# A change to a kernel

A Trainium2 kernel in Tile for eight cores. Each change is traced through the code before it is run; then its result is given, and at the end why.

## The inputs

From the reference program:

~~~python
D_MODEL = 2048
BATCH = 1
SEQ = 256
DEPTH = 1
CHUNK = 64
D_MIX = D_MODEL
GMLP_HEADS = 8
GMLP_HEAD_DIM = 128
GMLP_WIDTH = GMLP_HEADS * GMLP_HEAD_DIM
GMLP_BLOCK = 128
MLA_HEADS = 8
MLA_NOPE = 128
MLA_ROPE = 64
MLA_QK = MLA_NOPE + MLA_ROPE
MLA_V = 128
MLA_WIDTH = MLA_HEADS * MLA_V
MLA_Q_RANK = 512
MLA_KV_RANK = 256
ROPE_THETA = 10000.0
Q_BLOCK = 128
PEER_HEADS = 8
PEER_N_KEYS = 128
PEER_N_EXPERTS = PEER_N_KEYS * PEER_N_KEYS
PEER_D_KEY = 256
PEER_D_HALF = PEER_D_KEY // 2
PEER_TOPK = 16
PEER_TOKEN_BLOCK = 128
RMS_EPS = 1e-6
IN_COLS = 2 * GMLP_WIDTH + MLA_Q_RANK + MLA_KV_RANK + MLA_ROPE
SPLIT_POINTS = (2 * GMLP_WIDTH, 2 * GMLP_WIDTH + MLA_Q_RANK, 2 * GMLP_WIDTH + MLA_Q_RANK + MLA_KV_RANK)
kernel_name = "hybrid_gmlp_mla_peer_block"
_drawn_inputs = setup_float32
def setup_float32(seed: int = 0) -> dict:
    key = jax.random.key(0)
    ks = jax.random.split(key, 18)
    f32 = jnp.float32
    nrm = lambda k, shape, scale: jax.random.normal(k, shape, f32) * scale
    gain = lambda k, n: 1.0 + 0.05 * jax.random.normal(k, (DEPTH, n), f32)
    return {
        "x": nrm(ks[0], (BATCH, SEQ, D_MODEL), 1.0),
        "norm_mix_g": gain(ks[1], D_MODEL),
        "w_in": nrm(ks[2], (DEPTH, D_MODEL, IN_COLS), D_MODEL ** -0.5),
        "gmlp_vnorm_g": gain(ks[3], GMLP_WIDTH),
        "gmlp_ws": nrm(ks[4], (DEPTH, GMLP_HEADS, GMLP_BLOCK, GMLP_BLOCK), GMLP_BLOCK ** -0.5),
        "gmlp_bs": 1.0 + nrm(ks[5], (DEPTH, GMLP_HEADS, GMLP_BLOCK), 0.1),
        "mla_qnorm_g": gain(ks[6], MLA_Q_RANK),
        "mla_w_uq": nrm(ks[7], (DEPTH, MLA_Q_RANK, MLA_HEADS * MLA_QK), MLA_Q_RANK ** -0.5),
        "mla_kvnorm_g": gain(ks[8], MLA_KV_RANK),
        "mla_w_ukv": nrm(ks[9], (DEPTH, MLA_KV_RANK, MLA_HEADS * (MLA_NOPE + MLA_V)), MLA_KV_RANK ** -0.5),
        "mla_qk_q_g": gain(ks[10], MLA_QK),
        "mla_qk_k_g": gain(ks[11], MLA_QK),
        "w_out": nrm(ks[12], (DEPTH, D_MIX, D_MODEL), D_MIX ** -0.5),
        "norm_ffn_g": gain(ks[13], D_MODEL),
        "peer_w_q": nrm(ks[14], (DEPTH, D_MODEL, PEER_HEADS * PEER_D_KEY), D_MODEL ** -0.5),
        "peer_subkeys": nrm(ks[15], (DEPTH, PEER_HEADS, 2, PEER_N_KEYS, PEER_D_HALF), PEER_D_HALF ** -0.5),
        "peer_u": nrm(ks[16], (DEPTH, PEER_N_EXPERTS, D_MODEL), D_MODEL ** -0.5),
        "peer_v": nrm(ks[17], (DEPTH, PEER_N_EXPERTS, D_MODEL), PEER_HEADS ** -0.5),
    }
def setup_float32(seed=0):
    import zlib
    import numpy as np
    out = dict(_drawn_inputs(seed))
    spreads = {}
    factors = {'mla_qnorm_g': 4.453,
     'mla_kvnorm_g': 4.081,
     'mla_qk_q_g': 4.693,
     'mla_qk_k_g': 4.761,
     'gmlp_vnorm_g': 8.0,
     'gmlp_bs': 3.117,
     'norm_ffn_g': 3.927}
    for name, (base, spread) in spreads.items():
        noise = np.random.default_rng([zlib.crc32(name.encode()), seed]).standard_normal(out[name].shape)
        drawn = base * np.exp(spread * noise) if base else spread * noise
        out[name] = __import__('jax').numpy.asarray(drawn.astype(out[name].dtype))
    for name, factor in factors.items():
        out[name] = (out[name] * factor).astype(out[name].dtype)
    return out
def setup_inputs():
    return {k: jnp.asarray(v).astype(jnp.bfloat16) for k, v in setup_float32(0).items()}
~~~

## The kernel

This version passes the check below. Parts that the changes do not touch are left out, as marked.

~~~python
import numpy as np
import ml_dtypes
import concourse.bass as bass
from concourse import mybir
AL = mybir.AluOpType
AF = mybir.ActivationFunctionType
AX = mybir.AxisListType
BF = mybir.dt.bfloat16
F32 = mybir.dt.float32
U32 = mybir.dt.uint32
C8 = ("core_a", "core_b", "hbm")
EPS = 1e-6
_bf16 = ml_dtypes.bfloat16
def input_shard_spec():
    return {
        "w_out": (None, None, C8),
        "peer_w_q": (None, None, C8),
        "mla_w_uq": (None, None, C8),
        "mla_w_ukv": (None, None, C8),
        "gmlp_ws": (None, C8, None, None),
        "gmlp_bs": (None, C8, None),
        "gmlp_vnorm_g": (None, C8),
# ... lines 23 to 33 left out
    for tt in range(2):
# ... lines 35 to 44 left out
def kernel(tc, ins, outs):
    nc = tc.nc
    out = outs[0]
    mm = nc.tensor.matmul
    tr = nc.tensor.transpose
    V, S, G, Q = nc.vector, nc.scalar, nc.gpsimd, nc.sync
    ET = mybir.EngineType
    import contextlib
    with contextlib.ExitStack() as es:
        P = es.enter_context(tc.sbuf_pool(name="sb", bufs=1))
        PT = es.enter_context(tc.psum_pool(name="pt", bufs=2))
        PP = es.enter_context(tc.psum_pool(name="pp", bufs=4))
        es.enter_context(nc.allow_non_contiguous_dma("small gains"))
        VR = es.enter_context(tc.sbuf_pool(name="vr", bufs=1))
        UR = es.enter_context(tc.sbuf_pool(name="ur", bufs=1))
        top = [36 * 1024, 28 * 1024, 20 * 1024, 0]
        def sb(shape, dt, name, **k):
            return P.tile(shape, dt, name=name, **k)
        def va(shape, dt, name, off=None):
            n = int(np.prod(shape[1:])) * (4 if dt in (F32, U32) else 2)
            n = (n + 31) // 32 * 32
            if off is None:
                z = int(name in ("pr", "prb", "x2T", "sq", "PTs", "qkT")) or 2 * int(name in ("qkR", "krr", "t1", "t2", "qkb")) or 3 * int(name in ("ctb", "stb", "u1", "uT", "krs", "t3", "t4", "bsB", "vm", "gB"))
                off = top[z]
                top[z] += n
                assert top[0] <= 56 * 1024 and top[1] <= 36 * 1024 and top[2] <= 28 * 1024 and top[3] <= 8192, (name, top)
            return VR.tile(shape, dt, name=name, offset=off)
        def ur(shape, dt, name, slot):
            return UR.tile(shape, dt, name=name, offset=slot * 4096)
        def pt():
            return PT.tile([128, 1024], BF, name="ptt", tag="ptt")
        def pp():
            return PP.tile([128, 512], F32, name="ppt", tag="ppt")
        def ppb():
            return PP.tile([128, 1024], BF, name="ppb", tag="ppt")
        def pu():
            return PT.tile([128, 512], F32, name="put", tag="put")
        def after(inst, prev):
            tc.add_manual_dep(
                inst.ins, prev.ins.name,
                mybir.DependencyInfo(mybir.DependencyClass.Sync, mybir.DependencyReason.DATA), reason="load order",
            )
        identF = sb([128, 128], F32, "identF")
# ... lines 88 to 91 left out
        ident = sb([128, 128], BF, "ident")
# ... lines 93 to 111 left out
        ioC = sb([128, 128, 16], BF, "ioC")
        def rpow(dst, src, n):
            G.tensor_tensor(out=dst, in0=src, in1=mhalf[0 : src.shape[0], 0:n], op=AL.pow)
        T = [sb([128, 8, 256], BF, f"T{i}") for i in range(3)]
        T3 = [sb([128, 8, 128], BF, f"T3{i}") for i in range(2)]
        stC = sb([8, 256], F32, "stC")
        stV = sb([8, 256], F32, "stV")
        x2A = [sb([128, 8, 256], BF, f"x2A{m}") for m in range(2)]
        st2A = sb([8, 256], F32, "st2A")
        R4 = [sb([128, 48], BF, f"R4_{i}") for i in range(2)]
        cAll, mixA, mixB = T[0], T[1], T[2]
        Gr = [T[0], T[1]]
        shared = [*T, *T3, stC, stV, *x2A, st2A, *R4]
        cc = es.enter_context(
            tc.collective(replica_groups=[list(range(8))], shared_outs=[t[:] for t in shared], sems=24)
        )
        sems = list(cc.sems)
        es.enter_context(tc.manual_schedule())
        def bcast(dst, src, **pat):
            s = sems.pop(0)
            inc = cc.remote_dma_broadcast_einops(dst, src, remote_sem=s, **pat)
            cc.wait_inc(s, inc, acquire=[dst])
        x_sb = va([128, 2, 2048], BF, "x_sb", 0)
        xin = ins["x"]
        for tt in range(2):
            Q.dma_start(out=x_sb[:, tt, :], in_=xin[0, tt * 128 : tt * 128 + 128, :])
        gmix = va([128, 16], BF, "gmix")
        S.dma_start(out=gmix[:], in_=ins["norm_mix_g"][0, :].rearrange("(p k) -> p k", k=16))
        S.dma_start(out=grow[0:4, :], in_=ins["mla_qnorm_g"][0, :].rearrange("(k p) -> k p", p=128))
        S.dma_start(out=grow[4:6, :], in_=ins["mla_kvnorm_g"][0, :].rearrange("(k p) -> k p", p=128))
        S.dma_start(out=grow[6:8, 0:64], in_=ins["mla_kvnorm_g"][0, 192:256].partition_broadcast(2))
# ... lines 143 to 145 left out
        def wcols(off):
            return w_in[0, :, bass.ds(off, 128)].rearrange("(p k) c -> p k c", k=16)
# ... lines 148 to 150 left out
        Q.dma_start(out=win[:, 0:8, 256:384], in_=wc[:, 0:8, :])
        Q.dma_start(out=win[:, 8:16, 256:384], in_=wc[:, 8:16, :])
# ... lines 153 to 155 left out
        Q.dma_start(out=oh8[:], in_=eye8[:, bass.ds(pid, 1)])
        Q.dma_start(out=win[:, :, 128:256], in_=wcols(1024 + pid * 128))
        wuq = va([128, 4, 192], BF, "wuq")
        Q.dma_start(out=wuq[:], in_=ins["mla_w_uq"][0, :, :].rearrange("(k p) c -> p k c", p=128))
        wukv = va([128, 2, 256], BF, "wukv")
        Q.dma_start(out=wukv[:], in_=ins["mla_w_ukv"][0, :, :].rearrange("(k p) c -> p k c", p=128))
        cst = va([128, 260], F32, "cst")
        ctab = nc.inline_tensor(_consts(), name="ctab")
        Q.dma_start(out=cst[:], in_=ctab[:])
        brow = va([1, 2, 128], BF, "brow")
        Q.dma_start(out=brow[:, 0, :], in_=ins["gmlp_vnorm_g"][0:1, :])
        Q.dma_start(out=brow[:, 1, :], in_=ins["gmlp_bs"][0, 0:1, :])
        grw = va([1, 2, 192], BF, "grw")
        Q.dma_start(out=grw[:, 0, :], in_=ins["mla_qk_q_g"][0:1, :])
        Q.dma_start(out=grw[:, 1, :], in_=ins["mla_qk_k_g"][0:1, :])
        ws_sb = va([128, 128], BF, "ws_sb")
        Q.dma_start(out=ws_sb[:], in_=ins["gmlp_ws"][0, 0, :, :])
        gate1 = []
        gate1.append(Q.dma_start(out=win[:, :, 0:128], in_=wcols(pid * 128)))
        gate1.append(Q.dma_start(out=own[:], in_=eye8[bass.ds(pid, 1), :].to_broadcast([128, 8])))
        gffn = sb([128, 2], BF, "gffn")
        gate1.append(Q.dma_start(out=gffn[:], in_=ins["norm_ffn_g"][0, :].rearrange("(p m) -> p m", m=2)))
        sk = va([128, 2, 128], BF, "sk")
        gate1.append(Q.dma_start(out=sk[:], in_=ins["peer_subkeys"][0, 0, :, :, :].rearrange("h n d -> n h d")))
        wout = va([128, 16, 256], BF, "wout", 57344)
        woutr = ins["w_out"][0, :, :].rearrange("(k p) c -> p k c", p=128)
        gate1.append(Q.dma_start(out=wout[:, 0:8, :], in_=woutr[:, 0:8, :]))
        xc = va([128, 2, 256], BF, "xc")
        gate1.append(Q.dma_start(out=xc[:], in_=xin[0, :, bass.ds(pid * 256, 256)].rearrange("(a p) c -> p a c", p=128)))
        gate2 = [Q.dma_start(out=wout[:, 8:16, :], in_=woutr[:, 8:16, :])]
        UT = [None] * 16
        ust = [None] * 16
        Vt = [None] * 16
        wq = sb([128, 8, 2, 256], BF, "wq")
        def load_u(i):
            if 3 <= i < 7:
                ust[i] = ur([128, 2048], BF, f"ue{i}", 9 + i)
            else:
                ust[i] = P.tile([128, 2048], BF, name="ust", tag="ust", bufs=3)
            return Q.dma_start(out=ust[i][:], in_=ins["peer_u"][0, i * 128 : i * 128 + 128, :])
        def trans_u(i, engines, halves=(0, 1)):
            if 0 in halves:
                UT[i] = ur([128, 16, 128], BF, f"UT{i}", i)
            for h in halves:
                p = pt()
                for kk in range(8):
                    k = h * 8 + kk
                    R, m = k // 2, k % 2
                    tr(p[:, kk * 128 : kk * 128 + 128], ust[i][:, R * 256 + m : R * 256 + 256 : 2], ident[:])
                dst, src = UT[i][:, h * 8 : h * 8 + 8, :], p[:].rearrange("p (a b) -> p a b", a=8)
                if engines[h] == "v":
                    V.tensor_copy(dst, src)
                else:
                    S.copy(dst, src)
        def load_wq():
            return Q.dma_start(out=wq[:], in_=ins["peer_w_q"][0, :, :].rearrange("(r p m) c -> p r m c", p=128, m=2))
        def load_v(i):
            Vt[i] = VR.tile([128, 2048], BF, name=f"V{i}", offset=i * 4096)
            return Q.dma_start(out=Vt[i][:], in_=ins["peer_v"][0, i * 128 : i * 128 + 128, :])
        for i in range(3):
            gate2.append(load_u(i))
        def warm(n):
            wrm = pp()
            for _ in range(n):
                mm(wrm[:, 0:512], lhsT=wz[:, 0:128], rhs=wz[:], start=True, stop=True)
# ... lines 221 to 223 left out
        for tt in range(2):
# ... lines 225 to 228 left out
        V.tensor_scalar(out=gm1[:], in0=gmix[:], scalar1=-1.0, scalar2=None, op0=AL.add)
        xT = va([128, 16, 256], BF, "xT", 20480)
        for tt in range(2):
# ... lines 232 to 237 left out
        V.tensor_scalar(out=ssx[:], in0=ssx[:], scalar1=EPS, scalar2=None, op0=AL.add)
# ... lines 239 to 264 left out
        V.scalar_tensor_tensor(out=cT[:], in0=pc[:, 0:256], scalar=gcol[:, 0:1], in1=rxB[:], op0=AL.mult, op1=AL.mult)
        bcast(cAll[:], cT[:], repeat="R p t -> S p R t")
        c1 = va([128, 256], F32, "c1")
        V.tensor_tensor(out=c1[:], in0=pc[:, 0:256], in1=rxB[:], op=AL.mult)
        sqc = va([128, 256], BF, "sqc")
        V.tensor_tensor(out=sqc[:], in0=c1[:], in1=c1[:], op=AL.mult)
        psc = pp()
        mm(psc[0:1, 0:256], lhsT=ones[:, 0:1], rhs=sqc[:], start=True, stop=True)
        sc1 = va([1, 256], F32, "sc1")
        g1 = V.tensor_copy(sc1[:], psc[0:1, 0:256])
        bcast(stC[:], sc1[:], repeat="R p t -> S (R p) t")
        for k in range(12, 16):
            V.tensor_scalar(out=xg[:, k, :], in0=xT[:, k, :], scalar1=gmixf[:, k : k + 1], scalar2=None, op0=AL.mult)
        for d in gate1:
            after(d, g1)
        G.affine_select(
            out=ws_sb[:], in_=ws_sb[:], pattern=[[-1, 128]], compare_op=AL.is_ge, fill=0.0, base=0, channel_multiplier=1
# ... lines 282 to 295 left out
        V.scalar_tensor_tensor(out=gqc[:], in0=gcol[:, 2:3], scalar=192 ** -0.5, in1=gcol[:, 3:4], op0=AL.mult, op1=AL.mult)
# ... lines 297 to 308 left out
        for tt in range(2):
# ... lines 310 to 314 left out
        for tt in range(2):
            S.activation(v_sb[:, tt, :], pv[:, tt * 128 : tt * 128 + 128], AF.Gelu_apprx_tanh, scale=rx[:, tt : tt + 1])
        for tt in range(2):
            V.scalar_tensor_tensor(
                out=jk[:, tt, :], in0=v_sb[:, tt, :], scalar=1.0, in1=v_sb[:, tt, :], op0=AL.mult, op1=AL.mult,
                accum_out=st[:, tt : tt + 1],
            )
        def rope(dst, src, w, t1, t2):
            for h in range(2):
                V.tensor_tensor(out=t2[:, :, h * 32 : h * 32 + 32], in0=src[:, :, 32 - 32 * h : 64 - 32 * h], in1=stb[:, w, :, h, :], op=AL.mult)
            V.tensor_tensor(out=t1[:], in0=src, in1=ctb[:, w, :, :], op=AL.mult)
            V.tensor_tensor(out=dst, in0=t1[:], in1=t2[:], op=AL.add)
        warm(2)
        pq = pp()
        pkv = pp()
        pms = pp()
        for tt in range(2):
            mm(pms[:, 128 + tt * 4 : 130 + tt * 4], lhsT=stC[:, tt * 128 : tt * 128 + 128], rhs=cst[0:8, 256:258], start=True, stop=True)
        for tt in range(2):
            mm(pms[:, tt * 64 : tt * 64 + 64], lhsT=cAll[64:128, 6, tt * 128 : tt * 128 + 128], rhs=ident[64:128, 64:128], start=True, stop=True)
        for tt in range(2):
            for k in range(2):
                mm(pkv[:, tt * 256 : tt * 256 + 256], lhsT=cAll[:, 4 + k, tt * 128 : tt * 128 + 128], rhs=wukv[:, k, :], start=k == 0, stop=k == 1)
        for tt in range(2):
# ... lines 339 to 341 left out
        for tt in range(2):
# ... lines 343 to 347 left out
        V.tensor_scalar(out=M3[:], in0=pms[:, 128:136].rearrange("p (a b) -> p a b", a=2)[:, :, 0:2], scalar1=EPS, scalar2=None, op0=AL.add)
# ... lines 349 to 355 left out
        ss = va([128, 3, 2], F32, "ss")
# ... lines 357 to 362 left out
        for tt in range(2):
            S.activation(jq2[:], pkv[:, tt * 256 : tt * 256 + 128], AF.Square, accum_out=ss[:, 1, tt : tt + 1])
        rope(krr[:], krs[:], 1, t1, t2)
        for tt in range(2):
# ... lines 367 to 380 left out
        V.tensor_tensor(out=ss[:, 1, :], in0=ss[:, 1, :], in1=Mi[:], op=AL.mult)
        V.tensor_tensor(out=ss[:, 1, :], in0=ss[:, 1, :], in1=ss[:, 2, :], op=AL.add)
        V.tensor_scalar(out=ss[:, 1, :], in0=ss[:, 1, :], scalar1=1.0 / 192, scalar2=EPS, op0=AL.mult, op1=AL.add)
        ak = va([128, 2], F32, "ak")
        rpow(ak[:], ss[:, 1, :], 2)
        for tt in range(2):
# ... lines 387 to 391 left out
        V.tensor_tensor(out=a2k[:], in0=ak[:], in1=rkv[:], op=AL.mult)
        for tt in range(2):
            S.activation(qkb[:, tt, 1, 0:128], pkv[:, tt * 256 : tt * 256 + 128], AF.Copy, scale=a2k[:, tt : tt + 1])
            V.tensor_scalar(out=qkb[:, tt, 1, 128:192], in0=krr[:, tt, :], scalar1=ak[:, tt : tt + 1], scalar2=None, op0=AL.mult)
        V.tensor_scalar(out=ss[:, 2, :], in0=M3[:, :, 0], scalar1=EPS, scalar2=None, op0=AL.mult)
        V.scalar_tensor_tensor(out=ss[:, 0, :], in0=ss[:, 0, :], scalar=1.0 / 192, in1=ss[:, 2, :], op0=AL.mult, op1=AL.add)
# ... lines 398 to 401 left out
        for tt in range(2):
            tr(pT[:, tt * 128 : tt * 128 + 128], qkb[:, tt, 1, 0:128], ident[:])
        for tt in range(2):
# ... lines 405 to 409 left out
        for tt in range(2):
            tr(pT2[:, tt * 128 : tt * 128 + 128], qkb[:, tt, 0, 0:128], ident[:])
        for tt in range(2):
            tr(pT2[0:64, 256 + tt * 128 : 384 + tt * 128], qkb[:, tt, 0, 128:192], ident[:])
        u1 = va([128, 256], F32, "u1")
        V.tensor_tensor(out=u1[:], in0=pu_[:, 0:256], in1=rxB[:], op=AL.mult)
        uT = va([128, 256], BF, "uT")
        S.activation(uT[:], u1[:], AF.Gelu_apprx_tanh)
        V.tensor_scalar(out=qkT[:, 0, :], in0=pT2[:, 0:256], scalar1=gqc[:], scalar2=None, op0=AL.mult)
        V.tensor_copy(qkR[:, 1, :], pT[0:64, 256:512])
        V.tensor_copy(qkR[:, 0, :], pT2[0:64, 256:512])
        for tt in range(2):
            S.activation(vm[:, tt, :], pkv[:, tt * 256 + 128 : tt * 256 + 256], AF.Copy, scale=rkv[:, tt : tt + 1])
        def gmlp_a():
            pr3 = pp()
            for tt in range(2):
                mm(pr3[:, 256 + tt : 257 + tt], lhsT=stV[:, tt * 128 : tt * 128 + 128], rhs=cst[0:8, 258:259], start=True, stop=True)
            msv = va([128, 2], F32, "msv")
            V.tensor_scalar(out=msv[:], in0=pr3[:, 256:258], scalar1=EPS, scalar2=None, op0=AL.add)
            rv = va([128, 2], F32, "rv")
            rpow(rv[:], msv[:], 2)
            return pr3, rv
        vs = va([128, 2, 128], BF, "vs")
        av = va([128, 2, 128], F32, "av")
        def gmlp_v(rv):
            for tt in range(2):
                V.tensor_scalar(out=vs[:, tt, :], in0=v_sb[:, tt, :], scalar1=rv[:, tt : tt + 1], scalar2=None, op0=AL.mult)
        def gmlp_s(pr3):
            for tt in range(2):
                mm(pr3[:, tt * 128 : tt * 128 + 128], lhsT=vs[:, tt, :], rhs=wsT[:], start=True, stop=True)
        def gmlp_b(pr3):
            V.scalar_tensor_tensor(
                out=av[:], in0=pr3[:, 0:256].rearrange("p (a b) -> p a b", a=2), scalar=gcol[:, 1:2],
                in1=bsB[:].unsqueeze(1).to_broadcast([128, 2, 128]), op0=AL.mult, op1=AL.add,
            )
        def gmlp_c(av, uT):
            aT = va([128, 256], BF, "aT")
            ga1 = V.tensor_tensor(out=aT[:], in0=av[:].rearrange("p a b -> p (a b)"), in1=uT[:], op=AL.mult)
            bcast(mixA[:], aT[:], repeat="R p t -> S p R t")
        load_u(3)
        load_u(4)
        PTs = va([128, 3, 128], BF, "PTs")
        smx = va([128, 2], F32, "smx")
        ssm = va([128, 2], F32, "ssm")
        pr = va([128, 2, 256], F32, "pr")
        prb = va([128, 2, 256], BF, "prb")
        ga = gmlp_a()
        pS = [pu(), pu()]
        for tt in range(2):
            n = 128 * (tt + 1)
# ... lines 460 to 463 left out
        for tt in range(2):
# ... lines 465 to 473 left out
        for tt in range(2):
# ... lines 475 to 478 left out
        for tt in range(2):
            for b in range(tt + 1):
                s = tt + b
                tr(pPT[:, s * 128 : s * 128 + 128], prb[:, tt, b * 128 : b * 128 + 128], ident[:])
        gmlp_b(ga[0])
        gmlp_c(av, uT)
        for tt in range(2):
# ... lines 486 to 489 left out
                mm(pb2[:, q0 : q0 + 128], lhsT=vm[:, b, :], rhs=PTs[:, tt + b, :], start=b == 0, stop=b == tt)
        bT = va([128, 256], BF, "bT")
        gbT = V.tensor_copy(bT[:], pb2[:, 0:256])
        after(load_u(5), gbT)
        after(load_u(6), gbT)
        bcast(mixB[:], bT[:], repeat="R p t -> S p R t")
        trans_u(1, "sv")
        G.iota(io16[:], [[0, 16], [1, 16]], base=0, channel_multiplier=0, allow_small_or_imprecise_dtypes=True)
        G.iota(ioC[:], [[1, 128], [0, 16]], base=0, channel_multiplier=0, allow_small_or_imprecise_dtypes=True)
        gffnf = sb([128, 2], F32, "gffnf")
        V.tensor_copy(gffnf[:], gffn[:])
        px = [pu(), pu()]
        x2T = va([128, 2, 256], F32, "x2T")
        x2g = sb([128, 2, 256], BF, "x2g")
        for m in range(2):
            for R in range(8):
                mm(px[m][:, 0:256], lhsT=wout[:, R, m::2], rhs=mixA[:, R, :], start=R == 0, stop=False)
            for tt in range(2):
                mm(px[m][:, tt * 128 : tt * 128 + 128], lhsT=xc[:, tt, m::2], rhs=ident[:], start=False, stop=False)
        trans_u(2, "sv")
        for m in range(2):
            for R in range(8):
                mm(px[m][:, 0:256], lhsT=wout[:, 8 + R, m::2], rhs=mixB[:, R, :], start=False, stop=R == 7)
            V.tensor_scalar(out=x2g[:, m, :], in0=px[m][:, 0:256], scalar1=gffnf[:, m : m + 1], scalar2=None, op0=AL.mult)
            bcast(x2A[m][:], x2g[:, m, :], repeat="R p t -> S p R t")
            S.copy(x2T[:, m, :], px[m][:, 0:256])
        trans_u(3, "vs")
        sq = va([128, 2, 256], BF, "sq")
        S.activation(sq[:], x2T[:], AF.Square)
        pst = pp()
        for m in range(2):
            mm(pst[0:1, 0:256], lhsT=ones[:, 0:1], rhs=sq[:, m, :], start=m == 0, stop=m == 1)
        s2f = sb([1, 256], F32, "s2f")
        g2 = V.tensor_copy(s2f[:], pst[0:1, 0:256])
        bcast(st2A[:], s2f[:], repeat="R p t -> S (R p) t")
        p = pt()
        for h in range(2):
            tr(p[:, h * 128 : h * 128 + 128], sk[:, h, :], ident[:])
        skT = sb([128, 2, 128], BF, "skT")
        V.tensor_copy(skT[:], p[:, 0:256].rearrange("p (a b) -> p a b", a=2))
        trans_u(4, "vs")
        x2r = sb([128, 2, 256], F32, "x2r")
        for tt in range(2):
            pr2 = pp()
            for m in range(2):
                tr(pr2[:, m * 128 : m * 128 + 128], x2T[:, m, tt * 128 : tt * 128 + 128], identF[:])
            V.tensor_copy(x2r[:, tt, :].rearrange("p (a b) -> p b a", b=2), pr2[:, 0:256].rearrange("p (b a) -> p b a", b=2))
        r2 = sb([128, 2], F32, "r2")
        r2s = sb([128, 2], F32, "r2s")
        dg = sb([128, 256], F32, "dg")
        rB = sb([128, 256], F32, "rB")
        n2 = []
        def norm2_a():
            n2.append(pp())
            for tt in range(2):
                mm(n2[0][:, 256 + tt : 257 + tt], lhsT=st2A[:, tt * 128 : tt * 128 + 128], rhs=s2k[:], start=True, stop=True)
            V.tensor_scalar(out=r2s[:], in0=n2[0][:, 256:258], scalar1=EPS, scalar2=None, op0=AL.add)
            rpow(r2[:], r2s[:], 2)
            for tt in range(2):
                V.tensor_scalar(out=dg[:, tt * 128 : tt * 128 + 128], in0=identF[:], scalar1=r2[:, tt : tt + 1], scalar2=None, op0=AL.mult)
        def norm2_b():
            mm(n2[0][:, 0:256], lhsT=onesF[:], rhs=dg[:], start=True, stop=True)
            V.tensor_copy(rB[:], n2[0][:, 0:256])
        trans_u(5, "vs")
        s2k = sb([8, 1], F32, "s2k")
        V.tensor_copy(s2k[:], cst[0:8, 259:260])
        A = sb([128, 16, 256], BF, "A")
        pas = {}
        def u_blk(b):
            i, m = b // 2, b % 2
            if b % 4 == 0:
                pas[b // 4] = pu()
            for R in range(8):
                j = (i % 2) * 256
                mm(pas[i // 2][:, j : j + 256], lhsT=UT[i][:, R * 2 + m, :], rhs=x2A[m][:, R, :], start=m + R == 0, stop=m + R == 8)
        def u_act(i2):
            at = P.tile([128, 2, 256], F32, name="at", tag="at", bufs=2)
            V.tensor_tensor(out=at[:], in0=pas[i2][:].rearrange("p (a b) -> p a b", a=2), in1=rB[:].unsqueeze(1).to_broadcast([128, 2, 256]), op=AL.mult)
            S.activation(A[:, i2 * 2 : i2 * 2 + 2, :], at[:], AF.Gelu_apprx_tanh)
        qs = sb([128, 2, 256], BF, "qs")
        mv = sb([128, 2, 2, 16], F32, "mv")
        mi = sb([128, 2, 2, 16], U32, "mi")
# ... lines 572 to 583 left out
        gz = sb([128, 2], F32, "gz")
        pk = sb([128, 2, 3, 16], BF, "pk")
        pss = [None, None]
        def queries():
            pq2 = [pp(), pp()]
            for m in range(2):
                for h in range(2):
                    for R in range(8):
                        mm(pq2[h][:, 0:256], lhsT=wq[:, R, m, h * 128 : h * 128 + 128], rhs=x2A[m][:, R, :], start=m + R == 0, stop=m + R == 8)
            S.copy(qs[:, 0, :], pq2[0][:, 0:256])
            V.tensor_copy(qs[:, 1, :], pq2[1][:, 0:256])
        def scores(tt):
            pss[tt] = pp()
            for h in range(2):
                mm(pss[tt][:, h * 128 : h * 128 + 128], lhsT=qs[:, h, tt * 128 : tt * 128 + 128], rhs=skT[:, h, :], start=True, stop=True)
        def topk_a(tt):
            for h in range(2):
                sc = pss[tt][:, h * 128 : h * 128 + 128]
                V.max(out=mv[:, tt, h, 0:8], in_=sc)
                V.max_index(out=mi[:, tt, h, 0:8], in_max=mv[:, tt, h, 0:8], in_values=sc)
                V.match_replace(out=s2[:, h, :], in_to_replace=mv[:, tt, h, 0:8], in_values=sc, imm_value=-3e38)
                V.max(out=mv[:, tt, h, 8:16], in_=s2[:, h, :])
                V.max_index(out=mi[:, tt, h, 8:16], in_max=mv[:, tt, h, 8:16], in_values=s2[:, h, :])
        def topk_b(tt):
            V.tensor_copy(mif[:, tt, :, :], mi[:, tt, :, :])
            V.tensor_tensor(
                out=cand[:], in0=mv[:, tt, 0, :].unsqueeze(2).to_broadcast([128, 16, 16]),
                in1=mv[:, tt, 1, :].unsqueeze(1).to_broadcast([128, 16, 16]), op=AL.add,
            )
            cf = cand[:].rearrange("p a b -> p (a b)")
            cf2 = cand2[:].rearrange("p a b -> p (a b)")
            V.max(out=tv[:, tt, 0:8], in_=cf)
            V.max_index(out=tp[:, tt, 0:8], in_max=tv[:, tt, 0:8], in_values=cf)
            V.match_replace(out=cf2, in_to_replace=tv[:, tt, 0:8], in_values=cf, imm_value=-3e38)
            V.max(out=tv[:, tt, 8:16], in_=cf2)
            V.max_index(out=tp[:, tt, 8:16], in_max=tv[:, tt, 8:16], in_values=cf2)
            V.tensor_scalar(out=nb[:, tt : tt + 1], in0=tv[:, tt, 0:1], scalar1=r2[:, tt : tt + 1], scalar2=-1.0, op0=AL.mult, op1=AL.mult)
            V.tensor_scalar(out=tij[:, tt, 0, :], in0=tp[:, tt, :], scalar1=4, scalar2=None, op0=AL.logical_shift_right)
            V.tensor_scalar(out=tij[:, tt, 1, :], in0=tp[:, tt, :], scalar1=15, scalar2=None, op0=AL.bitwise_and)
            V.tensor_copy(tijb[:, tt, :, :], tij[:, tt, :, :])
            for h in range(2):
                V.tensor_tensor(out=ohs[:], in0=io16[:], in1=tijb[:, tt, h, :].unsqueeze(2).to_broadcast([128, 16, 16]), op=AL.is_equal)
                V.tensor_tensor(out=ohs[:], in0=ohs[:], in1=mif[:, tt, h, :].unsqueeze(1).to_broadcast([128, 16, 16]), op=AL.mult)
                V.tensor_reduce(out=e32[:, tt, h, :], in_=ohs[:], axis=AX.X, op=AL.add)
            V.tensor_copy(pk[:, tt, 0:2, :], e32[:, tt, :, :])
        def topk_c(tt):
            S.activation(ge[:, tt, :], tv[:, tt, :], AF.Exp, bias=nb[:, tt : tt + 1], scale=r2[:, tt : tt + 1], accum_out=gz[:, tt : tt + 1])
            V.reciprocal(gz[:, tt : tt + 1], gz[:, tt : tt + 1])
            V.tensor_scalar(out=pk[:, tt, 2, :], in0=ge[:, tt, :], scalar1=gz[:, tt : tt + 1], scalar2=None, op0=AL.mult)
        def send_pk(tt):
            pk_ps = pt()
            for a in range(3):
                tr(pk_ps[0:16, a * 128 : a * 128 + 128], pk[:, tt, a, :], ident[:])
            pkT = sb([16, 8, 3, 16], BF, f"pkT{tt}")
            V.tensor_copy(
                pkT[:].rearrange("p s a t -> p a s t"),
                pk_ps[0:16, 0:384].rearrange("p (a s t) -> p a s t", a=3, s=8),
            )
            bcast(R4[tt][:], pkT[:].rearrange("p s a t -> p s (a t)"), rearrange="R k S f -> S (R k) f")
        oh2, oh1, Gs = [None, None], [None, None], [None, None]
        def onehots(tt):
            oh2[tt] = ur([128, 128, 16], BF, f"oh2_{tt}", 4 + 2 * tt)
            oh1[tt] = ur([128, 128, 16], BF, f"oh1_{tt}", 5 + 2 * tt)
            bc = lambda o: R4[tt][:, o : o + 16].unsqueeze(1).to_broadcast([128, 128, 16])
            V.tensor_tensor(out=oh2[tt][:], in0=ioC[:], in1=bc(16), op=AL.is_equal)
            V.tensor_tensor(out=oh1[tt][:], in0=ioC[:], in1=bc(0), op=AL.is_equal)
            V.tensor_tensor(out=oh1[tt][:], in0=oh1[tt][:], in1=bc(32), op=AL.mult)
        def gates(tt):
            Gs[tt] = ur([128, 8, 16, 16], BF, f"Gs_{tt}", tt)
            for b in range(4):
                pg = pp()
                for t in range(4):
                    tk = b * 4 + t
                    mm(pg[:, t * 128 : t * 128 + 128], lhsT=oh2[tt][:, :, tk], rhs=oh1[tt][:, :, tk], start=True, stop=True)
                dst = Gs[tt][:, :, :, b * 4 : b * 4 + 4].rearrange("p c i t -> p (c i) t")
                src = pg[:].rearrange("p (t e) -> p e t", t=4)
                if b % 2:
                    V.tensor_copy(dst, src)
                else:
                    S.copy(dst, src)
            bcast(Gr[tt][:], Gs[tt][:].rearrange("p c i t -> p c (i t)"), rearrange="R p S f -> S p R f")
        H = [ur([128, 16, 128], BF, f"H{tt}", 2 + tt) for tt in range(2)]
        def hmul(tt, a, b):
            V.tensor_tensor(
                out=H[tt][:, a:b, :].rearrange("p i (r t) -> p i r t", r=8),
                in0=A[:, a:b, tt * 128 : tt * 128 + 128].rearrange("p i (r t) -> p i r t", r=8),
                in1=Gr[tt][:].rearrange("p r (i t) -> p i r t", i=16)[:, a:b, :, :], op=AL.mult,
            )
        nv = 0
        vd = []
        def next_v():
            i = len(vd)
            vd.append(load_v(i))
            if i >= 2:
                after(vd[i], vd[i - 2])
        for i in range(7, 16):
            l = load_u(i)
            if i == 7:
                after(l, g2)
                load_wq()
            if i >= 9:
                next_v()
        while len(vd) < 16:
            next_v()
        at_blk = {b: [] for b in range(32)}
        for j in range(6, 16):
            for h in range(2):
                at_blk[2 * (j - 5) + h].append(lambda j=j, h=h: trans_u(j, "ss", (h,)))
        at_blk[0] += [norm2_a]
        at_blk[2] += [norm2_b]
        at_blk[3] += [lambda: u_act(0)]
        at_blk[6] += [queries]
        at_blk[7] += [lambda: u_act(1)]
        at_blk[8] += [lambda: scores(0), lambda: scores(1), lambda: topk_a(0), lambda: topk_b(0)]
        at_blk[11] += [lambda: u_act(2)]
        at_blk[13] += [lambda: topk_a(1)]
        at_blk[14] += [lambda: topk_c(0)]
        at_blk[15] += [lambda: u_act(3), lambda: send_pk(0), lambda: topk_b(1)]
        at_blk[18] += [lambda: topk_c(1)]
        at_blk[19] += [lambda: u_act(4), lambda: send_pk(1), lambda: onehots(0)]
        at_blk[22] += [lambda: gates(0)]
        at_blk[23] += [lambda: u_act(5), lambda: onehots(1)]
        at_blk[25] += [lambda: gates(1)]
        at_blk[27] += [lambda: u_act(6), lambda: hmul(0, 0, 7), lambda: hmul(0, 7, 14), lambda: hmul(1, 0, 6)]
        at_blk[31] += [lambda: u_act(7), lambda: hmul(0, 14, 16), lambda: hmul(1, 6, 12), lambda: hmul(1, 12, 16)]
        for b in range(32):
            u_blk(b)
            for f in at_blk[b]:
                f()
        ownf = sb([128, 8], F32, "ownf")
        V.tensor_copy(ownf[:], own[:])
        part0 = ur([128, 8, 256], BF, "part0", 8)
        p0f = part0[:].rearrange("p s f -> p (s f)")
        for j in range(4):
            po = pp()
            for i in range(16):
                mm(po[:], lhsT=H[0][:, i, :], rhs=Vt[i][:, j * 512 : j * 512 + 512], start=i == 0, stop=i == 15)
            (V.tensor_copy if j % 2 else S.copy)(p0f[:, j * 512 : j * 512 + 512], po[:])
        bcast(T[2][:], part0[:], rearrange="R p S f -> S p R f")
        Vc = [Vt[i][:].rearrange("p (c f) -> p c f", c=8) for i in range(16)]
        outr = out[0, :, :].rearrange("(a p) (r c) -> a p r c", a=2, r=8)
        part1 = ur([128, 8, 128], BF, "part1", 9)
        for j in range(2):
            po = pp()
            for i in range(16):
                mm(po[:], lhsT=H[1][:, i, :], rhs=Vc[i][:, j * 4 : j * 4 + 4, 0:128], start=i == 0, stop=i == 15)
            (V.tensor_copy if j % 2 else S.copy)(part1[:, j * 4 : j * 4 + 4, :], po[:].rearrange("p (c f) -> p c f", c=4))
            if j == 0:
                red0 = ur([128, 256], F32, "red0", 4)
                V.tensor_reduce(out=red0[:], in_=T[2][:].rearrange("p r f -> p f r"), axis=AX.X, op=AL.add)
                fin0 = qs[:, 0, :]
                V.tensor_tensor(out=fin0, in0=red0[:], in1=x2r[:, 0, :], op=AL.add)
                bcast(x2A[0][:], fin0, repeat="R p t -> S p R t")
                Q.dma_start(out=outr[0], in_=x2A[0][:])
        bcast(T3[0][:], part1[:], rearrange="R p S f -> S p R f")
        RB = [T[0], T[1], x2A[1], T[2]]
        finB = ur([128, 4, 256], BF, "finB", 5)
        redB = ur([128, 256], F32, "redB", 6)
        def fold(u):
            if u < 2:
                V.tensor_reduce(out=redB[:], in_=RB[u][:].rearrange("p r f -> p f r"), axis=AX.X, op=AL.add)
                V.tensor_copy(finB[:, u, :], redB[:])
            else:
                pf = pu()
                for R in range(8):
                    mm(pf[:, 0:256], lhsT=ident[:], rhs=RB[u][:, R, :], start=R == 0, stop=R == 7)
                V.tensor_copy(finB[:, u, :], pf[:, 0:256])
            Q.dma_start(out=outr[1][:, 2 * u : 2 * u + 2, 128:256], in_=finB[:, u, :].rearrange("p (c f) -> p c f", c=2))
        for u in range(4):
            po = pp()
            for i in range(16):
                mm(po[:, 0:256], lhsT=H[1][:, i, :], rhs=Vc[i][:, 2 * u : 2 * u + 2, 128:256], start=i == 0, stop=i == 15)
            partB = ur([128, 256], BF, f"partB{u}", 10 + u)
            for c in range(2):
                V.scalar_tensor_tensor(
                    out=partB[:, c * 128 : c * 128 + 128], in0=x2r[:, 1, 128:256], scalar=ownf[:, 2 * u + c : 2 * u + c + 1],
                    in1=po[:, c * 128 : c * 128 + 128], op0=AL.mult, op1=AL.add,
                )
            bcast(RB[u][:], partB[:], repeat="R p t -> S p R t")
            if u == 1:
                red1 = ur([128, 128], F32, "red1", 7)
                V.tensor_reduce(out=red1[:], in_=T3[0][:].rearrange("p r f -> p f r"), axis=AX.X, op=AL.add)
                fin1 = qs[:, 1, 0:128]
                V.tensor_tensor(out=fin1, in0=red1[:], in1=x2r[:, 1, 0:128], op=AL.add)
                bcast(T3[1][:], fin1, repeat="R p t -> S p R t")
                Q.dma_start(out=outr[1][:, :, 0:128], in_=T3[1][:])
            if u >= 2:
                fold(u - 2)
        fold(2)
        fold(3)
~~~

## The check

Each version is built for the chip and then run in the instruction-level simulator with its race detector on. The run must end, and the outputs must be finite and agree with the reference within bounds. A version can fail by a data race, a semaphore race, a deadlock, NaN or inf, wrong values, a read of memory that it has not written, or a refusal by the build. The simulator fills memory that was never written with NaN and refuses most reads of bytes that still belong to an earlier tile. Tile gives a tile its slot at its first write; tiles of one tag take their slots in the order in which the code first writes them, while other ready work may be reordered; a deadlock over slots is found when the kernel is built.

## Change 1, to the kernel above

~~~diff
--- before.py
+++ after.py
@@ -268,6 +268,7 @@
         V.tensor_tensor(out=c1[:], in0=pc[:, 0:256], in1=rxB[:], op=AL.mult)
         sqc = va([128, 256], BF, "sqc")
         V.tensor_tensor(out=sqc[:], in0=c1[:], in1=c1[:], op=AL.mult)
+        warm(3)
         psc = pp()
         mm(psc[0:1, 0:256], lhsT=ones[:, 0:1], rhs=sqc[:], start=True, stop=True)
         sc1 = va([1, 256], F32, "sc1")
@@ -324,7 +325,6 @@
                 V.tensor_tensor(out=t2[:, :, h * 32 : h * 32 + 32], in0=src[:, :, 32 - 32 * h : 64 - 32 * h], in1=stb[:, w, :, h, :], op=AL.mult)
             V.tensor_tensor(out=t1[:], in0=src, in1=ctb[:, w, :, :], op=AL.mult)
             V.tensor_tensor(out=dst, in0=t1[:], in1=t2[:], op=AL.add)
-        warm(2)
         pq = pp()
         pkv = pp()
         pms = pp()
@@ -447,7 +447,6 @@
             ga1 = V.tensor_tensor(out=aT[:], in0=av[:].rearrange("p a b -> p (a b)"), in1=uT[:], op=AL.mult)
             bcast(mixA[:], aT[:], repeat="R p t -> S p R t")
         load_u(3)
-        load_u(4)
         PTs = va([128, 3, 128], BF, "PTs")
         smx = va([128, 2], F32, "smx")
         ssm = va([128, 2], F32, "ssm")
@@ -490,8 +489,8 @@
                 mm(pb2[:, q0 : q0 + 128], lhsT=vm[:, b, :], rhs=PTs[:, tt + b, :], start=b == 0, stop=b == tt)
         bT = va([128, 256], BF, "bT")
         gbT = V.tensor_copy(bT[:], pb2[:, 0:256])
-        after(load_u(5), gbT)
-        after(load_u(6), gbT)
+        after(load_u(4), gbT)
+        load_wq()
         bcast(mixB[:], bT[:], repeat="R p t -> S p R t")
         trans_u(1, "sv")
         G.iota(io16[:], [[0, 16], [1, 16]], base=0, channel_multiplier=0, allow_small_or_imprecise_dtypes=True)
@@ -500,40 +499,42 @@
         V.tensor_copy(gffnf[:], gffn[:])
         px = [pu(), pu()]
         x2T = va([128, 2, 256], F32, "x2T")
+        sq = va([128, 2, 256], BF, "sq")
         x2g = sb([128, 2, 256], BF, "x2g")
         for m in range(2):
             for R in range(8):
                 mm(px[m][:, 0:256], lhsT=wout[:, R, m::2], rhs=mixA[:, R, :], start=R == 0, stop=False)
             for tt in range(2):
                 mm(px[m][:, tt * 128 : tt * 128 + 128], lhsT=xc[:, tt, m::2], rhs=ident[:], start=False, stop=False)
-        trans_u(2, "sv")
         for m in range(2):
             for R in range(8):
                 mm(px[m][:, 0:256], lhsT=wout[:, 8 + R, m::2], rhs=mixB[:, R, :], start=False, stop=R == 7)
             V.tensor_scalar(out=x2g[:, m, :], in0=px[m][:, 0:256], scalar1=gffnf[:, m : m + 1], scalar2=None, op0=AL.mult)
             bcast(x2A[m][:], x2g[:, m, :], repeat="R p t -> S p R t")
-            S.copy(x2T[:, m, :], px[m][:, 0:256])
-        trans_u(3, "vs")
-        sq = va([128, 2, 256], BF, "sq")
-        S.activation(sq[:], x2T[:], AF.Square)
+            S.activation(sq[:, m, :], px[m][:, 0:256], AF.Square)
+        trans_u(2, "vv", (0,))
         pst = pp()
         for m in range(2):
             mm(pst[0:1, 0:256], lhsT=ones[:, 0:1], rhs=sq[:, m, :], start=m == 0, stop=m == 1)
         s2f = sb([1, 256], F32, "s2f")
         g2 = V.tensor_copy(s2f[:], pst[0:1, 0:256])
         bcast(st2A[:], s2f[:], repeat="R p t -> S (R p) t")
+        for m in range(2):
+            S.copy(x2T[:, m, :], px[m][:, 0:256])
+        trans_u(2, "vv", (1,))
         p = pt()
         for h in range(2):
             tr(p[:, h * 128 : h * 128 + 128], sk[:, h, :], ident[:])
         skT = sb([128, 2, 128], BF, "skT")
         V.tensor_copy(skT[:], p[:, 0:256].rearrange("p (a b) -> p a b", a=2))
-        trans_u(4, "vs")
+        trans_u(3, "vs")
         x2r = sb([128, 2, 256], F32, "x2r")
-        for tt in range(2):
-            pr2 = pp()
-            for m in range(2):
-                tr(pr2[:, m * 128 : m * 128 + 128], x2T[:, m, tt * 128 : tt * 128 + 128], identF[:])
-            V.tensor_copy(x2r[:, tt, :].rearrange("p (a b) -> p b a", b=2), pr2[:, 0:256].rearrange("p (b a) -> p b a", b=2))
+        def residual():
+            for tt in range(2):
+                pr2 = pp()
+                for m in range(2):
+                    tr(pr2[:, m * 128 : m * 128 + 128], x2T[:, m, tt * 128 : tt * 128 + 128], identF[:])
+                V.tensor_copy(x2r[:, tt, :].rearrange("p (a b) -> p b a", b=2), pr2[:, 0:256].rearrange("p (b a) -> p b a", b=2))
         r2 = sb([128, 2], F32, "r2")
         r2s = sb([128, 2], F32, "r2s")
         dg = sb([128, 256], F32, "dg")
@@ -550,7 +551,8 @@
         def norm2_b():
             mm(n2[0][:, 0:256], lhsT=onesF[:], rhs=dg[:], start=True, stop=True)
             V.tensor_copy(rB[:], n2[0][:, 0:256])
-        trans_u(5, "vs")
+            for m in range(2):
+                V.tensor_tensor(out=x2A[m][:], in0=x2A[m][:], in1=rB[:].unsqueeze(1).to_broadcast([128, 8, 256]), op=AL.mult)
         s2k = sb([8, 1], F32, "s2k")
         V.tensor_copy(s2k[:], cst[0:8, 259:260])
         A = sb([128, 16, 256], BF, "A")
@@ -563,9 +565,7 @@
                 j = (i % 2) * 256
                 mm(pas[i // 2][:, j : j + 256], lhsT=UT[i][:, R * 2 + m, :], rhs=x2A[m][:, R, :], start=m + R == 0, stop=m + R == 8)
         def u_act(i2):
-            at = P.tile([128, 2, 256], F32, name="at", tag="at", bufs=2)
-            V.tensor_tensor(out=at[:], in0=pas[i2][:].rearrange("p (a b) -> p a b", a=2), in1=rB[:].unsqueeze(1).to_broadcast([128, 2, 256]), op=AL.mult)
-            S.activation(A[:, i2 * 2 : i2 * 2 + 2, :], at[:], AF.Gelu_apprx_tanh)
+            S.activation(A[:, i2 * 2 : i2 * 2 + 2, :], pas[i2][:].rearrange("p (a b) -> p a b", a=2), AF.Gelu_apprx_tanh)
         qs = sb([128, 2, 256], BF, "qs")
         mv = sb([128, 2, 2, 16], F32, "mv")
         mi = sb([128, 2, 2, 16], U32, "mi")
@@ -584,12 +584,14 @@
         gz = sb([128, 2], F32, "gz")
         pk = sb([128, 2, 3, 16], BF, "pk")
         pss = [None, None]
-        def queries():
-            pq2 = [pp(), pp()]
-            for m in range(2):
-                for h in range(2):
-                    for R in range(8):
-                        mm(pq2[h][:, 0:256], lhsT=wq[:, R, m, h * 128 : h * 128 + 128], rhs=x2A[m][:, R, :], start=m + R == 0, stop=m + R == 8)
+        pq2 = []
+        def queries(m):
+            if m == 0:
+                pq2.extend([pp(), pp()])
+            for h in range(2):
+                for R in range(8):
+                    mm(pq2[h][:, 0:256], lhsT=wq[:, R, m, h * 128 : h * 128 + 128], rhs=x2A[m][:, R, :], start=m + R == 0, stop=m + R == 8)
+        def queries_out():
             S.copy(qs[:, 0, :], pq2[0][:, 0:256])
             V.tensor_copy(qs[:, 1, :], pq2[1][:, 0:256])
         def scores(tt):
@@ -676,11 +678,10 @@
             vd.append(load_v(i))
             if i >= 2:
                 after(vd[i], vd[i - 2])
-        for i in range(7, 16):
+        for i in range(5, 16):
             l = load_u(i)
-            if i == 7:
+            if i == 5:
                 after(l, g2)
-                load_wq()
             if i >= 9:
                 next_v()
         while len(vd) < 16:
@@ -689,22 +690,25 @@
         for j in range(6, 16):
             for h in range(2):
                 at_blk[2 * (j - 5) + h].append(lambda j=j, h=h: trans_u(j, "ss", (h,)))
-        at_blk[0] += [norm2_a]
-        at_blk[2] += [norm2_b]
-        at_blk[3] += [lambda: u_act(0)]
-        at_blk[6] += [queries]
-        at_blk[7] += [lambda: u_act(1)]
-        at_blk[8] += [lambda: scores(0), lambda: scores(1), lambda: topk_a(0), lambda: topk_b(0)]
-        at_blk[11] += [lambda: u_act(2)]
-        at_blk[13] += [lambda: topk_a(1)]
-        at_blk[14] += [lambda: topk_c(0)]
-        at_blk[15] += [lambda: u_act(3), lambda: send_pk(0), lambda: topk_b(1)]
-        at_blk[18] += [lambda: topk_c(1)]
-        at_blk[19] += [lambda: u_act(4), lambda: send_pk(1), lambda: onehots(0)]
-        at_blk[22] += [lambda: gates(0)]
-        at_blk[23] += [lambda: u_act(5), lambda: onehots(1)]
-        at_blk[25] += [lambda: gates(1)]
-        at_blk[27] += [lambda: u_act(6), lambda: hmul(0, 0, 7), lambda: hmul(0, 7, 14), lambda: hmul(1, 0, 6)]
+        queries(0)
+        norm2_a()
+        queries(1)
+        queries_out()
+        trans_u(4, "sv")
+        norm2_b()
+        scores(0)
+        scores(1)
+        trans_u(5, "ss")
+        at_blk[0] += [lambda: topk_a(0), lambda: topk_b(0), lambda: topk_a(1), lambda: topk_b(1)]
+        for i2 in range(7):
+            at_blk[4 * i2 + 3] += [lambda i2=i2: u_act(i2)]
+        at_blk[12] += [lambda: topk_c(0), lambda: topk_c(1)]
+        at_blk[13] += [lambda: send_pk(0)]
+        at_blk[14] += [lambda: send_pk(1), lambda: onehots(0)]
+        at_blk[18] += [lambda: gates(0), lambda: onehots(1)]
+        at_blk[21] += [lambda: gates(1), residual]
+        at_blk[25] += [lambda: hmul(0, 0, 6), lambda: hmul(0, 6, 12)]
+        at_blk[28] += [lambda: hmul(0, 12, 14), lambda: hmul(1, 0, 6)]
         at_blk[31] += [lambda: u_act(7), lambda: hmul(0, 14, 16), lambda: hmul(1, 6, 12), lambda: hmul(1, 12, 16)]
         for b in range(32):
             u_blk(b)
@@ -722,52 +726,46 @@
         bcast(T[2][:], part0[:], rearrange="R p S f -> S p R f")
         Vc = [Vt[i][:].rearrange("p (c f) -> p c f", c=8) for i in range(16)]
         outr = out[0, :, :].rearrange("(a p) (r c) -> a p r c", a=2, r=8)
-        part1 = ur([128, 8, 128], BF, "part1", 9)
+        x2m = ur([128, 8, 64], F32, "x2m", 7)
+        V.tensor_tensor(
+            out=x2m[:], in0=x2r[:, 1, 192:256].unsqueeze(1).to_broadcast([128, 8, 64]),
+            in1=ownf[:].unsqueeze(2).to_broadcast([128, 8, 64]), op=AL.mult,
+        )
+        def fold(src, n, x2, dst, fin, name, slot):
+            red = ur([128, n], F32, name, slot)
+            V.tensor_reduce(out=red[:], in_=src.rearrange("p r f -> p f r"), axis=AX.X, op=AL.add)
+            V.tensor_tensor(out=fin, in0=red[:], in1=x2, op=AL.add)
+            bcast(dst, fin, repeat="R p t -> S p R t")
+        part1 = ur([128, 8, 192], BF, "part1", 9)
         for j in range(2):
             po = pp()
             for i in range(16):
                 mm(po[:], lhsT=H[1][:, i, :], rhs=Vc[i][:, j * 4 : j * 4 + 4, 0:128], start=i == 0, stop=i == 15)
-            (V.tensor_copy if j % 2 else S.copy)(part1[:, j * 4 : j * 4 + 4, :], po[:].rearrange("p (c f) -> p c f", c=4))
+            S.copy(part1[:, j * 4 : j * 4 + 4, 0:128], po[:].rearrange("p (c f) -> p c f", c=4))
             if j == 0:
-                red0 = ur([128, 256], F32, "red0", 4)
-                V.tensor_reduce(out=red0[:], in_=T[2][:].rearrange("p r f -> p f r"), axis=AX.X, op=AL.add)
-                fin0 = qs[:, 0, :]
-                V.tensor_tensor(out=fin0, in0=red0[:], in1=x2r[:, 0, :], op=AL.add)
-                bcast(x2A[0][:], fin0, repeat="R p t -> S p R t")
-                Q.dma_start(out=outr[0], in_=x2A[0][:])
-        bcast(T3[0][:], part1[:], rearrange="R p S f -> S p R f")
-        RB = [T[0], T[1], x2A[1], T[2]]
-        finB = ur([128, 4, 256], BF, "finB", 5)
-        redB = ur([128, 256], F32, "redB", 6)
-        def fold(u):
-            if u < 2:
-                V.tensor_reduce(out=redB[:], in_=RB[u][:].rearrange("p r f -> p f r"), axis=AX.X, op=AL.add)
-                V.tensor_copy(finB[:, u, :], redB[:])
-            else:
-                pf = pu()
-                for R in range(8):
-                    mm(pf[:, 0:256], lhsT=ident[:], rhs=RB[u][:, R, :], start=R == 0, stop=R == 7)
-                V.tensor_copy(finB[:, u, :], pf[:, 0:256])
-            Q.dma_start(out=outr[1][:, 2 * u : 2 * u + 2, 128:256], in_=finB[:, u, :].rearrange("p (c f) -> p c f", c=2))
-        for u in range(4):
+                fold(T[2][:], 256, x2r[:, 0, :], x2A[0][:], qs[:, 0, :], "red0", 4)
+        bcast(T3[0][:], part1[:, :, 0:128], rearrange="R p S f -> S p R f")
+        Q.dma_start(out=outr[0], in_=x2A[0][:])
+        po = pp()
+        for i in range(16):
+            mm(po[:], lhsT=H[1][:, i, :], rhs=Vc[i][:, :, 128:192], start=i == 0, stop=i == 15)
+        S.copy(part1[:, :, 128:192], po[:].rearrange("p (c f) -> p c f", c=8))
+        bcast(T[2][:, :, 0:64], part1[:, :, 128:192], rearrange="R p S f -> S p R f")
+        fold(T3[0][:], 128, x2r[:, 1, 0:128], T3[1][:], qs[:, 1, 0:128], "red1", 5)
+        Q.dma_start(out=outr[1][:, :, 0:128], in_=T3[1][:])
+        finB = ur([128, 2, 256], BF, "finB", 6)
+        for u in range(2):
             po = pp()
             for i in range(16):
-                mm(po[:, 0:256], lhsT=H[1][:, i, :], rhs=Vc[i][:, 2 * u : 2 * u + 2, 128:256], start=i == 0, stop=i == 15)
+                mm(po[:, 0:256], lhsT=H[1][:, i, :], rhs=Vc[i][:, 4 * u : 4 * u + 4, 192:256], start=i == 0, stop=i == 15)
             partB = ur([128, 256], BF, f"partB{u}", 10 + u)
-            for c in range(2):
-                V.scalar_tensor_tensor(
-                    out=partB[:, c * 128 : c * 128 + 128], in0=x2r[:, 1, 128:256], scalar=ownf[:, 2 * u + c : 2 * u + c + 1],
-                    in1=po[:, c * 128 : c * 128 + 128], op0=AL.mult, op1=AL.add,
-                )
-            bcast(RB[u][:], partB[:], repeat="R p t -> S p R t")
-            if u == 1:
-                red1 = ur([128, 128], F32, "red1", 7)
-                V.tensor_reduce(out=red1[:], in_=T3[0][:].rearrange("p r f -> p f r"), axis=AX.X, op=AL.add)
-                fin1 = qs[:, 1, 0:128]
-                V.tensor_tensor(out=fin1, in0=red1[:], in1=x2r[:, 1, 0:128], op=AL.add)
-                bcast(T3[1][:], fin1, repeat="R p t -> S p R t")
-                Q.dma_start(out=outr[1][:, :, 0:128], in_=T3[1][:])
-            if u >= 2:
-                fold(u - 2)
-        fold(2)
-        fold(3)
+            V.tensor_tensor(out=partB[:], in0=po[:, 0:256], in1=x2m[:, 4 * u : 4 * u + 4, :].rearrange("p c f -> p (c f)"), op=AL.add)
+            bcast(T[u][:], partB[:], repeat="R p t -> S p R t")
+        fold(T[2][:, :, 0:64], 64, x2r[:, 1, 128:192], x2A[1][:, :, 0:64], qs[:, 1, 128:192], "red2", 13)
+        Q.dma_start(out=outr[1][:, :, 128:192], in_=x2A[1][:, :, 0:64])
+        for u in range(2):
+            pf = pu()
+            for R in range(8):
+                mm(pf[:, 0:256], lhsT=ident[:], rhs=T[u][:, R, :], start=R == 0, stop=R == 7)
+            V.tensor_copy(finB[:, u, :], pf[:, 0:256])
+            Q.dma_start(out=outr[1][:, 4 * u : 4 * u + 4, 192:256], in_=finB[:, u, :].rearrange("p (c f) -> p c f", c=4))
~~~

### Trace

1. The hunks in order:
 - `warm(3)` moves ahead of `psc`, one tile of tag `ppt`.
 - `load_u(4)` moves behind `gbT`, `load_u(5)` and `load_u(6)` behind `g2`, and `load_wq()` earlier.
 - `sq` is squared straight from `px[m]`. `x2T` is copied later, and UT2 is transposed in two halves.
 - The x2r transposes become `residual`, run at block 21.
 - `norm2_b` scales `x2A` in place, and `u_act` loses `at`.
 - `queries` is split and runs before block 0. The block table is rearranged.
 - The tail changes: `part1` has 192 columns per core, T[2] gets a second broadcast in columns 0:64, T[0] and T[1] take `partB`, and x2A[1] takes the last fold.

2. PSUM tags. `wrm` has no reader, so it is free once its three matmuls end, before PE reaches `psc`. Later the `ppt` order is `pst`, `pq2[0]`, `pq2[1]`, `n2[0]`, `pss[0]`, `pss[1]`. The fifth of the live set, `pss[1]`, can have the slot of `pst` or of `pq2[0]`, since `queries_out` precedes `scores`. Tag `put`: px[0] and px[1] are released by the x2T copies before `pas[0]` at block 0. Block 8 needs the slot of `pas[0]`, freed by `u_act(0)` at block 3. No cycle arises.

3. Are accumulation groups damaged? `queries(0)` opens `pq2[0]` and `pq2[1]`, and `norm2_a` writes a third bank before `queries(1)` continues. A start flag clears only its own bank, so both partial sums survive.

4. Does scaling `x2A` in place disturb the scores? PE reads raw `x2A[0]` and `x2A[1]` in both query calls. `norm2_b` is written after them, so Tile orders its V write behind those local reads. Every `u_blk` comes later and sees scaled values, which is why `u_act` needs no `rB`. Top-k still applies `r2` to raw scores. The values agree apart from bf16 rounding.

5. U loads. Tiles 3 to 6 use UR slots 12 to 15, and tiles 0, 1, 2 and 7 onward use the three `ust` slots. Tile 7 takes the slot of tile 0 and tile 9 that of tile 2, whose second half is transposed before the loads are written. Tile 10 waits for `trans_u(7)` at blocks 4 and 5, tile 15 for `trans_u(12)` at 14 and 15. `trans_u(5)` comes after `load_u(5)` in the code. UT6, first used at block 12, is filled at blocks 2 and 3.

6. UR reuse. `onehots(0)` at block 14 takes slots 4 and 5; UT4 and UT5 end at blocks 9 and 11. `onehots(1)` at block 18 takes slots 6 and 7; UT7 ends at 15. In the tail, `x2m` is 2048 bytes in slot 7, `part1` 3072 in slot 9, and `finB`, `partB`, `red0`, `red1`, `red2` each fit 4096.

7. Does the late `residual` block a load? `x2T` lies in VR between 28 and 36 KiB, where V7 and V8 go. `load_v(7)` therefore waits for block 21 on the Q queue. All U loads precede V7 in that queue, so PE reaches block 21, provided the broadcasts are not issued from Q. The issuing engine of `remote_dma_broadcast_einops` is not printed. No cycle is shown.

8. Gate products. At block 25 `hmul(0, 0, 6)` and `hmul(0, 6, 12)` need A rows 0 to 11, complete with `u_act(5)` at 23. At block 28 rows 12 and 13 come from `u_act(6)` at 27. Block 31 completes both halves: 0 to 6 to 12 to 14 to 16, and 0 to 6 to 12 to 16. Coverage is full.

9. Broadcast count: cAll, stC, presumably stV in a left-out line, mixA, mixB, two x2A, st2A, two R4, two Gr, then T[2], x2A[0], T3[0], T[2] again, T3[1], T[0], T[1], x2A[1]. That is 20 of 24 semaphores.

10. Cross-core reuse of T[0] and T[1]. `partB` is written on V after the folds of T[2] and T3[0]. Receipt of T[2] means every core sent `part0`, half of whose copies are V instructions behind all `hmul` calls. So all cores have finished with Gr before `partB` leaves. x2A[1] is written after the second T[2] fold, when all `u_blk` reads are over.

11. Cross-core reuse of T[2]. Core Y reads the whole of T[2] in `fold(T[2][:], 256, ...)` on V. Core X then runs `S.copy(part1[:, :, 128:192], ...)` and `bcast(T[2][:, :, 0:64], part1[:, :, 128:192], ...)`, which writes Y's T[2] columns 0:64. What tells X that Y's reduction ended?
 - The source comes from PE, through H[1] and Vc, and from S. Neither waits for a remote arrival at this point.
 - A local dependency on T[2] can hold X behind X's own reduction only.
 - Y's completion would show in the arrival of Y's fin0 in `x2A[0]`. Its printed consumer is `Q.dma_start(out=outr[0], in_=x2A[0][:])`, on Q, which feeds nothing into the broadcast.
 - T3[0] from Y would not show it either: both `part1` copies are now `S.copy`, so T3[0] can leave Y before Y's V reduction.

12. The old code tested alike: T[2] was reused only at u = 3. Its `partB` was a V instruction behind `red1`, which had received T3[0]. The second half of that `part1` was a `V.tensor_copy` written behind `red0`. So receipt of T3[0] proved that every core had finished T[2]. The change removes both links, the V copy and the V fold before the send.

13. Could `cc.wait_inc(s, inc, acquire=[dst])` close it? If it holds the issuing queue, the wait for x2A[0] would precede the second T[2] send and prove all reductions done. The printed lines do not say which engine waits. The Trainium skill's overview says engines run in parallel and synchronize only through semaphores, so no order may be assumed.

14. Weighing: schedule, banks, slots and arithmetic close. The riskiest access is the second broadcast into T[2], with no printed path from a remote core's `red0` to the sender. The forecast is an unordered write against a read in SBUF across cores, with a pass remaining if the wait blocks the sending queue.

Verdict before the run: it fails with a data race (chance of passing: 42 in 100).

### Result

The version failed with a data race.

~~~text
concourse.bass_interp.WorkerRaceCondition: Worker process crashed during simulation: 1 (exit code 1), 2 (exit code 1), 3 (exit code 1), 4 (exit code 1), 5 (exit code 1), 6 (exit code 1), 7 (exit code 1), 8 (exit code 1)
Worker 1 raised bass_rust.RaceCondition: Multi-core race on T2_137: prior op issued by core 0, current op issued by core 4 (detected on core 0)
WRITE(T2_137) without proper synchronization with prior op READ(T2_137) which is core 0 DVE instruction #185, but this WRITE is only synchronized with core 0 DVE instructions through #183.
Prior Instruction I-1709 : DVE TensorReduce wait:S[DMAHOSTGEN1_88]>=64 out=[dt.float32@red0_1708_set:[[256, 128], [1, 256]]] in=[dt.bfloat16@T2_137_set:[[2048, 128], [1, 256], [256, 8]]] op=AluOpType.add axis=AxisListType.X  update:S[DVE_88]++1 layer=timed_kernel
Current Instruction I-1752 :  PL RemoteDMABroadcastHostgenTriggerAnt wait:S[Activation_88]>=85 out=[dt.bfloat16@T2_137_set:[[2048, 128], [256, 8], [1, 64]]] in=[dt.bfloat16@part1_1689_set+128:[[1536, 128], [192, 8], [1, 64]]] contiguous_bytes=128 remote_sem=116 remote_sem_name=collective_15_88 local_sem_update=SyncUpdate(sync_type='semaphore', id=125, ant_name='DMAHOSTGEN0_88', update_mode='sem-add-imm', update_value=16, update_reg=None) src_stride_d=384 src_stride_i=262144 src_stride_j=0 dst_stride_s=512 dst_stride_i=262144 dst_stride_j=0 dim_i=128 dim_j=1 dst_shared=False cce=0 cce_dtype=0 r [cut]
Prior Instruction Traceback:
File "kernel.py", line 746, in kernel
fold(T[2][:], 256, x2r[:, 0, :], x2A[0][:], qs[:, 0, :], "red0", 4)
File "kernel.py", line 736, in fold
V.tensor_reduce(out=red[:], in_=src.rearrange("p r f -> p f r"), axis=AX.X, op=AL.add)
Current Instruction Traceback:
File "kernel.py", line 753, i
~~~

## Trying a fix

Step 11: core 4's trigger I-1752 writes core 0's T2_137 but waits only for Activation_88 >= 85; it is ordered through core 0's DVE #183, while `red0`'s TensorReduce is #185. A repair needs that order or an unread destination; a fresh tile keeps the early send.

~~~diff
--- before.py
+++ after.py
@@ -122,5 +122,6 @@
         cAll, mixA, mixB = T[0], T[1], T[2]
         Gr = [T[0], T[1]]
-        shared = [*T, *T3, stC, stV, *x2A, st2A, *R4]
+        T4 = sb([128, 8, 64], BF, "T4")
+        shared = [*T, *T3, T4, stC, stV, *x2A, st2A, *R4]
         cc = es.enter_context(
             tc.collective(replica_groups=[list(range(8))], shared_outs=[t[:] for t in shared], sems=24)
@@ -751,5 +752,5 @@
             mm(po[:], lhsT=H[1][:, i, :], rhs=Vc[i][:, :, 128:192], start=i == 0, stop=i == 15)
         S.copy(part1[:, :, 128:192], po[:].rearrange("p (c f) -> p c f", c=8))
-        bcast(T[2][:, :, 0:64], part1[:, :, 128:192], rearrange="R p S f -> S p R f")
+        bcast(T4[:], part1[:, :, 128:192], rearrange="R p S f -> S p R f")
         fold(T3[0][:], 128, x2r[:, 1, 0:128], T3[1][:], qs[:, 1, 0:128], "red1", 5)
         Q.dma_start(out=outr[1][:, :, 0:128], in_=T3[1][:])
@@ -762,5 +763,5 @@
             V.tensor_tensor(out=partB[:], in0=po[:, 0:256], in1=x2m[:, 4 * u : 4 * u + 4, :].rearrange("p c f -> p (c f)"), op=AL.add)
             bcast(T[u][:], partB[:], repeat="R p t -> S p R t")
-        fold(T[2][:, :, 0:64], 64, x2r[:, 1, 128:192], x2A[1][:, :, 0:64], qs[:, 1, 128:192], "red2", 13)
+        fold(T4[:], 64, x2r[:, 1, 128:192], x2A[1][:, :, 0:64], qs[:, 1, 128:192], "red2", 13)
         Q.dma_start(out=outr[1][:, :, 128:192], in_=x2A[1][:, :, 0:64])
         for u in range(2):
~~~

`T4` has one broadcast into it and one fold out of it, so no earlier remote read can meet the write. It adds 1024 bytes per partition, while the removed `at` tiles gave back 4096. The semaphore count stays the same. T[0], T[1], x2A[0] and x2A[1] are rewritten after V has received every `part0`, which follows their last reads. What remains is a hidden fault in the tail or a value bound. Chance of passing: 85 in 100.

The patched version passed the check.

The run confirms that a tile of its own for columns 128:192 removes the race, and the check finds no second fault; the patched version was not run on a chip. The patch cures the fault and adds no order. It gives up 1024 bytes per partition and the reuse of `T[2]`. Another place to mend is the tail's order: `T3[0]` sent behind the Vector fold of `T[2]` and folded before a Vector copy of `part1[:, :, 128:192]`, at the cost of the early send.

## Why change 1 failed

A shared buffer may be sent into again only when what the send is ordered behind proves that every receiver has ended its last read. The rule comes from the message and the stated `wait_inc` behaviour: the wait holds this core's later accesses to the buffers in `acquire`.

Before the change, `T[2]` was rewritten at u = 3, by a broadcast of `partB`, a Vector write behind `red1` that rested on every core's `T3[0]`, as step 12 says.

On a chip no harm is shown (not run), so on this evidence only the checker objects, though no printed line guarantees the order.

The trace in hindsight. The forecast was right. Step 11 decided it, with step 12 naming the lost protection.

Step 7 is false in "`load_v(7)` therefore waits": 768 + 2048 + 1024 bytes plus at least 512 for `qkT` precede `x2T`, so it starts beyond 32 KiB, under V8. Step 2's "fifth of the live set, `pss[1]`" holds only with `pst` left out; in the order that the step lists, `pss[1]` is the sixth.

Step 11's "T3[0] can leave Y before Y's V reduction" is likely false: the message shows a send triggered on Pool, and in Pool's order `T3[0]` goes behind the `x2A[0]` send that needs `fin0`. The finding survives, since no `T3[0]` read precedes the send.

The message settles the doubt of step 7 about the issuing engine; the stated `wait_inc` behaviour settles that of step 13, since the wait holds no queue. Step 9 guessed `stV`; `collective_15` fits its count.

To carry over. When a shared buffer is sent into a second time, check that the sender has consumed something proving every receiver finished its last read; moving the source's copy from Vector to Scalar, or the fold behind the send, can remove that proof.
